# A change to a kernel

A Trainium2 kernel in raw Bass. Each change is traced through the code before it is run; then its result is given, and at the end why.

## The inputs

From the reference program:

~~~python
D_MODEL = 1024
BATCH = 1
SEQ = 256
DEPTH = 1
N_MIXERS = 2
EPS = 1e-5
CONV_WIDTH = 31
CONF_INNER = D_MODEL
SSM_EXPAND = 2
D_INNER = SSM_EXPAND * D_MODEL
SSM_HEAD_DIM = 64
SSM_HEADS = D_INNER // SSM_HEAD_DIM
SSM_GROUPS = 8
SSM_STATE = 128
SSM_CONV = 4
SSD_CHUNK = 128
SSM_CONV_DIM = D_INNER + 2 * SSM_GROUPS * SSM_STATE
SSM_IN_WIDTH = 2 * D_INNER + 2 * SSM_GROUPS * SSM_STATE + SSM_HEADS
N_EXPERTS = 32
TOP_K = 4
D_FF = D_MODEL
SWIGLU_LIMIT = 7.0
SWIGLU_ALPHA = 1.702
MOE_BLOCK = 256
kernel_name = 'hybrid_conformer_mamba2_moe_adaln'
~~~

The reference program's inputs, by name, type and shape:

~~~text
x: float32 [1, 256, 1024]
c: float32 [1, 1024]
ada_w: float32 [1, 1024, 6144]
ada_b: float32 [1, 6144]
mix_norm_g: float32 [1, 1024]
ffn_norm_g: float32 [1, 1024]
conf_pw1_w: float32 [1, 1024, 2048]
conf_pw1_b: float32 [1, 2048]
conf_dw_w: float32 [1, 31, 1024]
conf_dw_b: float32 [1, 1024]
conf_ln_g: float32 [1, 1024]
conf_ln_b: float32 [1, 1024]
conf_pw2_w: float32 [1, 1024, 1024]
conf_pw2_b: float32 [1, 1024]
ssm_in_w: float32 [0, 1024, 6176]
ssm_conv_w: float32 [0, 4, 4096]
ssm_conv_b: float32 [0, 4096]
ssm_dt_bias: float32 [0, 32]
ssm_a_log: float32 [0, 32]
ssm_d: float32 [0, 32]
ssm_norm_g: float32 [0, 2048]
ssm_out_w: float32 [0, 2048, 1024]
router_w: float32 [1, 1024, 32]
router_b: float32 [1, 32]
exp_w1: float32 [1, 32, 1024, 2048]
exp_b1: float32 [1, 32, 2048]
exp_w2: float32 [1, 32, 1024, 1024]
exp_b2: float32 [1, 32, 1024]
final_norm_g: float32 [1024]
~~~

## The kernel

This version passes the check below. Parts that the changes do not touch are left out, as marked.

~~~python
from contextlib import ExitStack
import concourse.bass as bass
from concourse import mybir
F32 = mybir.dt.float32
BF16 = mybir.dt.bfloat16
I32 = mybir.dt.int32
U32 = mybir.dt.uint32
ALU = mybir.AluOpType
ACT = mybir.ActivationFunctionType
AX = mybir.AxisListType
P = 128
EPS = 1e-5
LIMIT = 7.0
ALPHA = 1.702
TOP_K = 4
NARROW = 64
WIDE = 128
RING = 12
UNROLL = 2
PE_TAPS, PE_TAPS_LAST = 3, 9
POOL_TAPS, POOL_TAPS_LAST = 12, 10
DIAGS = PE_TAPS + PE_TAPS_LAST
def build_trunk(nc, x, c, ada_w, ada_b, mix_g, ffn_g, pw1_w, pw1_b, dw_w, dw_b, ln_g, ln_b,
                pw2_w, pw2_b, router_w, router_b, exp_w1, exp_b1, exp_w2, exp_b2, final_g, out):
    T, D = x.shape[1], x.shape[2]
    E = router_w.shape[2]
    F = exp_w2.shape[2]
    TAPS = dw_w.shape[1]
    PAD = TAPS - 1
    KT = D // P
    TT = T // P
    H = F // 2
    EXTRA = 8
    NCH = 12
    GROUPS = 3
# ... lines 36 to 41 left out
    CH_EXP = len(stream)
    assert E == 32 and T == 2 * WIDE and D == 1024 and NCH == RING and CH_EXP % RING == 0
    ctx = ExitStack()
    with ctx:
        def sb(name, shape, dt=F32):
            return ctx.enter_context(nc.sbuf_tensor(name, shape, dt))
        def sem(name):
            return ctx.enter_context(nc.semaphore(name))
        def share(t):
            on_pe = PE_TAPS_LAST if t == KT - 1 else PE_TAPS
            return on_pe, on_pe + (POOL_TAPS_LAST if t == KT - 1 else POOL_TAPS)
        diags_to = [sum(share(u)[0] for u in range(t + 1)) for t in range(KT)]
        def pairs(t):
            return (share(t)[1] - share(t)[0]) // 2
# ... lines 56 to 76 left out
        onehotT = sb("onehotT", [P, 2, TT, P])
# ... lines 78 to 81 left out
        xg = sb("xg", [P, 2, KT, WIDE])
        dwrow = xg[:, :, :, :].rearrange("p a k s -> p (a k s)")[0:TAPS, 0:D]
        act = sb("act", [P, F])
        actT = sb("actT", [P, 8, P])
        poolsum, products = (xg[:, 1 - n, :, :].rearrange("p (b n a) s -> p b n (a s)", b=2, n=2) for n in range(2))
        def pair(n):
            return products[:, n % 2, :, :]
        modrow = actT[:, 0:4, :].rearrange("p q c -> p (q c)")
        ysb = sb("ysb", [P, 2, H])
# ... lines 91 to 96 left out
        b1s = sb("b1s", [3 * E, 2 * F], BF16)
        b1f = sb("b1f", [E, 2 * F])[:, :]
        b2f = sb("b2f", [P, H])
        g2half = sb("g2half", [P, H])
        g2full = sb("g2full", [P, D])
# ... lines 102 to 105 left out
        ones_bf = sb("ones_bf", [P, P], BF16)
        before = sb("before", [P, P], BF16)
        pick = sb("pick", [P, 2, P])
        iota_n = sb("iota_n", [P, 2, NARROW])
        iota_w = sb("iota_w", [P, 2, WIDE])
        iota_e = sb("iota_e", [P, E])
        eps = sb("eps", [P, 1])
# ... lines 113 to 128 left out
        wide = sb("wide", [P, E + 2], I32)
# ... lines 130 to 134 left out
        bias_of = sb("bias_of", [3 * E, 2, WIDE], BF16)
# ... lines 136 to 138 left out
        first = sb("first", [P, E])
# ... lines 140 to 142 left out
        bank = [ctx.enter_context(nc.psum_tensor(f"bank{n}", [P, 512], F32)) for n in range(8)]
        S_PS = [bank[6:8], bank[4:6]]
# ... lines 145 to 170 left out
        y_ready, sc_done, acc_done, u_clamped, mid_act = (sem(n) for n in
            ("y_ready", "scattered", "accumulated", "u_clamped", "glu_product"))
# ... lines 173 to 176 left out
        def w_slot(n):
            return ring[:, n % RING, :]
        def chunk_in(n):
            return landed[n % RING], 16 * (n // RING + 1)
        def widths(eng, it):
            return [eng.value_load(wide[0:1, bass.ds(it * UNROLL + j, 1)], min_val=0, max_val=1)
                    for j in range(UNROLL + 2)]
        def either(eng, is_wide, emit):
            with eng.If(is_wide > 0):
                emit(True)
            with eng.Else():
                emit(False)
        @block.sync
        def _(sp):
            def row(v, at, k):
                sp.dma_start(vrow[at:at + k, :], v.rearrange("(r b) -> r b", b=P)).then_inc(s_vec, 16)
            sp.dma_start(acc[:, :, :], x[0].rearrange("(t p) d -> p t d", p=P)).then_inc(s_x, 16)
            row(c[0], C0, 8)
# ... lines 195 to 228 left out
            def expert(i, e):
                for q in range(NCH):
                    sp.wait_ge(used, i * NCH + (CH_EXP + q - RING + 1))
                    if q < KT:
                        dst = w_slot(q)
                        src = w1_rows[bass.ds(e, 1), q, :, :].rearrange("e p n -> (e p) n")
                    else:
                        dst = w_slot(q).rearrange("p (a n) -> p a n", a=2)
                        src = w2_rows[bass.ds(e, 1), q - KT, :, :, :].rearrange("e p a n -> (e p) a n")
                    sp.dma_start(dst, src).then_inc(landed[q], 16)
# ... lines 239 to 252 left out
        def _(pool):
            n = [0]
            def step(ins):
                n[0] += 1
                ins.then_inc(pool_s, 1)
            added = [0]
            step(pool.memset(ident[:, :], 0.0))
            step(pool.memset(pick[:, :, :], 0.0))
            step(pool.memset(before[:, :], 1.0))
            pool.wait_ge(pool_s, 3)
            pool.affine_select(out=ident[:, :], in_=ident[:, :], compare_op=ALU.not_equal, fill=1.0,
                               base=0, pattern=[[-1, P]], channel_multiplier=1).then_inc(s_const, 1)
            for r in range(2):
                pool.affine_select(out=pick[:, r, :], in_=pick[:, r, :], compare_op=ALU.not_equal, fill=1.0,
                                   base=-(64 + 32 * r), pattern=[[0, P]], channel_multiplier=1).then_inc(s_const, 1)
            pool.affine_select(out=before[:, :], in_=before[:, :], compare_op=ALU.is_gt, fill=0.0,
                               base=0, pattern=[[1, P]], channel_multiplier=-1).then_inc(s_const, 1)
            pool.iota(iota_w[:, :, :], pattern=[[WIDE, 2], [1, WIDE]], base=0, channel_multiplier=0,
                      allow_small_or_imprecise_dtypes=True).then_inc(s_const, 1)
            pool.iota(iota_n[:, :, :], pattern=[[0, 2], [1, NARROW]], base=0, channel_multiplier=0,
                      allow_small_or_imprecise_dtypes=True).then_inc(s_const, 1)
            pool.iota(iota_e[:, :], pattern=[[1, E]], base=0, channel_multiplier=0,
                      allow_small_or_imprecise_dtypes=True).then_inc(s_const, 1)
            for t in range(KT):
                sums = poolsum[:, t % 2, :, :]
                for m in range(1, pairs(t)):
                    pool.wait_ge(s_prod, 2 * (pairs_to[t] - (pairs(t) - 1 - m)))
                    if m > 1:
                        pool.wait_ge(g_added, added[0])
                    pool.tensor_tensor(sums, sums, pair(added[0]), ALU.add).then_inc(g_added, 1)
                    added[0] += 1
                pool.wait_ge(g_added, added[0])
                pool.tensor_tensor(sums[:, 0, :], sums[:, 0, :], sums[:, 1, :], ALU.add).then_inc(g_taps, 1)
            for b in (0, 2):
                t, d0 = b // 2, (b % 2) * 512
                pool.wait_ge(s_mid, b + 1)
                pool.tensor_tensor(hsplit[:, 2, t, d0:d0 + 512], rest[b], hsplit[:, 1, t, d0:d0 + 512],
                                   ALU.subtract).then_inc(s_lo, 1)
        @block.scalar
        def _(a):
            n = [0]
            def step(ins):
                n[0] += 1
                ins.then_inc(act_s, 1)
                return n[0]
# ... lines 298 to 305 left out
            def squares(lo, hi, src):
                return a.activation(scratch[:, lo:hi, :], src[:, lo:hi, :], ACT.Square)
# ... lines 308 to 311 left out
            def sqrt(k, b):
                a.wait_ge(p_st, k)
                a.wait_ge(s_const_v, 1)
                a.activation(root, bank[b][:, 0:T], ACT.Sqrt, bias=eps[:, 0:1]).then_inc(s_root, 1)
            sqrt(1, 6)
            def modrow_out(g):
                a.wait_ge(used, number["ada", g * KT + KT - 1] + 1)
                if g:
                    a.wait_ge(p_row, g)
                a.activation(modrow, bank[7][:, :], ACT.Copy).then_inc(s_row, 1)
            modrow_out(0)
            def diagonals(t):
                if t >= 2:
                    a.wait_ge(p_taps, t - 1)
                for m in range(share(t)[0]):
                    s = (t % 2) * PE_TAPS + m
                    a.activation(diag[:, s, :], ident[:, :], ACT.Copy,
                                 scale=dwcol[:, t * TAPS + m:t * TAPS + m + 1]).then_inc(s_diag, 1)
# ... lines 330 to 392 left out
            def high(b):
                t, d0 = b // 2, (b % 2) * 512
                a.wait_ge(p_h2, b + 1)
                a.activation(hsplit[:, 0, t, d0:d0 + 512], bank[1 + b][:, :], ACT.Copy).then_inc(s_hi, 1)
# ... lines 397 to 405 left out
            for t in range(TT):
                a.activation(prob[:, t, :], top[:, t, 0:TOP_K], ACT.Exp, bias=negm[:, t:t + 1],
                             accum_out=psum4[:, t:t + 1]).then_inc(s_prob, 1)
            def xg_out(cnt, b, w):
                a.wait_ge(xg_done, cnt)
                if w:
                    a.activation(xg[:, b, 0:4, :], bank[4][:, :].rearrange("p (k s) -> p k s", k=4), ACT.Copy)
                    a.activation(xg[:, b, 4:8, :], bank[5][:, :].rearrange("p (k s) -> p k s", k=4),
                                 ACT.Copy).then_inc(xg_ready, 1)
                else:
                    a.activation(xg[:, b, :, 0:NARROW], bank[4][:, :].rearrange("p (k s) -> p k s", k=KT),
                                 ACT.Copy).then_inc(xg_ready, 1)
            def oT_out(cnt, b):
                a.wait_ge(oT_done, cnt)
                a.activation(onehotT[:, b, :, :], bank[6][:, 0:TT * P].rearrange("p (t s) -> p t s", t=TT),
                             ACT.Copy).then_inc(oT_ready, 1)
            def sigmoids(i2, w):
                c = H if w else H // 2
                for h in range(2):
                    a.wait_ge(g_clamped, i2 + (h + 1))
                    a.activation(act[:, h * c:(h + 1) * c], g_lim[h][:, 0:c], ACT.Sigmoid,
                                 scale=ALPHA).then_inc(sig_ready, 1)
            def actT_out(i2, w):
                q = 4 if w else 2
                for h in range(2):
                    a.wait_ge(aT_done, i2 + (h + 1))
                    a.activation(actT[:, q * h:q * h + q, :],
                                 bank[5 - h][:, 0:q * P].rearrange("p (q s) -> p q s", q=q),
                                 ACT.Copy).then_inc(aT_ready, 1)
            def item(it, j, ws):
                i, i2 = it * UNROLL, it * (2 * UNROLL) + 2 * j
                either(a, ws[j + 1], lambda w: sigmoids(i2, w))
                either(a, ws[j + 2], lambda w: xg_out(i + (j + 2), 1 - j, w))
                oT_out(i + (j + 2), 1 - j)
                either(a, ws[j + 1], lambda w: actT_out(i2, w))
            a.wait_ge(s_tab, 1)
            w0 = a.value_load(wide[0:1, 1:2], min_val=0, max_val=1)
            oT_out(1, 0)
            either(a, w0, lambda w: xg_out(1, 0, w))
            with a.Fori(0, E // UNROLL) as it:
                ws = widths(a, it)
                for j in range(UNROLL):
                    item(it, j, ws)
            more = a.value_load(extras[0:1, 0:1], min_val=0, max_val=EXTRA)
            with a.If(more > 0):
                with a.Fori(0, more) as i:
                    with a.If(i > 0):
                        oT_out(i + (E + 1), 0)
                        xg_out(i + (E + 1), 0, True)
                    sigmoids(i * 2 + 2 * E, True)
                    actT_out(i * 2 + 2 * E, True)
            for t in range(TT):
                a.wait_ge(s_sum, 1)
                a.activation(ring[:, t, 0:D], acc[:, t, :], ACT.Square, accum_out=ssq[:, t:t + 1]).then_inc(s_ssq, 1)
# ... lines 460 to 464 left out
        def _(v):
            n = [0]
            def step(ins):
                n[0] += 1
                ins.then_inc(dve, 1)
                return n[0]
            def link(ins):
                v.wait_ge(dve, step(ins))
# ... lines 473 to 494 left out
            def rstd_out(k):
                v.wait_ge(s_root, k)
                v.reciprocal(rstd, root).then_inc(s_rstd, 1)
                v.wait_ge(s_rstd, k)
            def over_tiles(ap, k):
                return ap.unsqueeze(1).to_broadcast([P, k, T])
# ... lines 501 to 515 left out
            def modulation(g):
                v.wait_ge(p_row, g + 1)
                turned = bank[0][:, :].rearrange("p (q j r) -> p j q r", q=4, j=4)[:, :, :, 0]
                v.tensor_tensor(modcol[:, g, :].rearrange("p (j q) -> p j q", j=4), turned,
                                vcol[:, AB + 16 * g:AB + 16 * g + 16].rearrange("p (j q) -> p j q", j=4),
                                ALU.add).then_inc(s_mod, 1)
                v.wait_ge(s_mod, g + 1)
# ... lines 523 to 529 left out
            def gated(t):
                v.wait_ge(s_glu, t + 1)
                v.scalar_tensor_tensor(out=upad[:, t, PAD:], in0=bank[1 + t % 2][:, 0:T],
                                       scalar=vcol[:, PB1 + t:PB1 + t + 1], in1=glu[:, t % 2, :],
                                       op0=ALU.add, op1=ALU.mult).then_inc(s_u, 1)
# ... lines 535 to 554 left out
            def others_taps(t):
                v.wait_ge(p_taps, t + 1)
                link(v.tensor_tensor(conv[:, t, :], conv[:, t, :], bank[3 + t % 2][:, 0:T], ALU.add))
                v.wait_ge(g_taps, t + 1)
                v.tensor_tensor(conv[:, t, :], conv[:, t, :], poolsum[:, t % 2, 0, :], ALU.add).then_inc(s_conv, 1)
# ... lines 560 to 584 left out
            v.wait_ge(dve, n[0])
            for r in range(2):
                step(v.tensor_copy(g2half[64 * r:64 * r + 64, :], g2full[64 * r:64 * r + 64, r * H:(r + 1) * H]))
            for m in range(KT):
                v.wait_ge(s_y2, m + 1)
                v.tensor_tensor(xT[:, m, :], xT[:, m, :], glu[:, m % 2, :], ALU.add).then_inc(s_x2, 1)
            v.wait_ge(s_x2, KT)
# ... lines 592 to 624 left out
            def rest_of(b):
                t, d0 = b // 2, (b % 2) * 512
                v.wait_ge(s_hi, b + 1)
                v.tensor_tensor(rest[b], bank[1 + b][:, :], hsplit[:, 0, t, d0:d0 + 512], ALU.subtract
                                ).then_inc(s_rest, 1)
            def low(b):
                t, d0 = b // 2, (b % 2) * 512
                v.wait_ge(s_mid, b + 1)
                v.tensor_tensor(hsplit[:, 2, t, d0:d0 + 512], rest[b], hsplit[:, 1, t, d0:d0 + 512],
                                ALU.subtract).then_inc(s_lov, 1)
# ... lines 635 to 638 left out
                                        scalar=1.0, in1=mask[:, :, :], op0=ALU.add, op1=ALU.mult))
            link(v.tensor_scalar(slot[:, :, 0:E], slot[:, :, 0:E], -1.0, None, ALU.add))
            counts = bank[0][:, TT * E:TT * E + E]
            step(v.tensor_scalar(wide[:, 1:E + 1], counts, float(NARROW), None, ALU.is_gt))
            link(v.tensor_scalar(over[:, :], counts, float(WIDE), None, ALU.is_gt))
            link(v.tensor_reduce(most[:, :], over[:, :], AX.X, ALU.add))
            step(v.tensor_scalar(wide[:, E + 1:E + 2], most[:, :], 0.0, None, ALU.is_gt))
            v.tensor_copy(extras[:, :], most[:, :]).then_inc(s_tab, 1)
            rest_of(2)
            rest_of(3)
            v.wait_ge(s_tab, 1)
            def select(i, b, w, second=0):
                iota = iota_w[:, second, :] if w else iota_n[:, :, :].rearrange("p a s -> p (a s)")
                m = WIDE if w else NARROW
                for t in range(TT):
                    v.tensor_scalar(onehot[:, b, t, :], iota, slot[:, t, bass.ds(i, 1)], None,
                                    ALU.is_equal).then_inc(sel_ready, 1)
                    v.tensor_scalar(onehot_bf[:, b, t, 0:m], iota[:, 0:m], slot[:, t, bass.ds(i, 1)], None,
                                    ALU.is_equal).then_inc(sel_ready, 1)
                v.tensor_copy(bias_of[:, b, 0:m], bsel[:, bass.ds(i, 1)].to_broadcast([3 * E, m])
                              ).then_inc(sel_ready, 1)
            w0 = v.value_load(wide[0:1, 1:2], min_val=0, max_val=1)
            either(v, w0, lambda w: select(0, 0, w))
            low(1)
            low(3)
            v.wait_ge(s_prob, TT)
# ... lines 665 to 679 left out
            def take_b2():
                v.wait_ge(p_b2, 1)
                v.wait_ge(s_x2c, 4)
                for t in range(TT):
                    for r in range(2):
                        ins = v.tensor_tensor(acc[:, t, r * H:(r + 1) * H], acc[:, t, r * H:(r + 1) * H],
                                              S_PS[t][r][:, :], ALU.add)
                ins.then_inc(acc_done, 1)
            def accumulate(i2, i, t):
                v.wait_ge(sc_done, i2 + t + 1)
                for r in range(2):
                    ins = v.scalar_tensor_tensor(out=acc[:, t, r * H:(r + 1) * H], in0=S_PS[t][r][:, :],
                                                 scalar=gate[:, t, bass.ds(i, 1)],
                                                 in1=acc[:, t, r * H:(r + 1) * H], op0=ALU.mult, op1=ALU.add)
                ins.then_inc(acc_done, 1)
            def activations(i2, w):
                c = H if w else H // 2
                for h in range(2):
                    g_ps, u_ps = (bank[2 * h + n][:, :] if w else bank[n][:, h * c:(h + 1) * c] for n in range(2))
                    v.tensor_scalar(g_lim[h][:, 0:c], g_ps, LIMIT, None, ALU.min).then_inc(g_clamped, 1)
                    v.tensor_scalar(u_lim[h][:, 0:c], u_ps, LIMIT, -LIMIT, ALU.min, ALU.max).then_inc(u_clamped, 1)
                for h in range(2):
                    v.wait_ge(u_clamped, i2 + (h + 1))
                    v.wait_ge(g_clamped, i2 + (h + 1))
                    v.scalar_tensor_tensor(out=u_lim[h][:, 0:c], in0=u_lim[h][:, 0:c], scalar=1.0,
                                           in1=g_lim[h][:, 0:c], op0=ALU.add, op1=ALU.mult).then_inc(mid_act, 1)
                for h in range(2):
                    v.wait_ge(mid_act, i2 + (h + 1))
                    v.wait_ge(sig_ready, i2 + (h + 1))
                    v.tensor_tensor(act[:, h * c:(h + 1) * c], act[:, h * c:(h + 1) * c], u_lim[h][:, 0:c],
                                    ALU.mult).then_inc(act_ready, 1)
            def y_out(w):
                if w:
                    v.tensor_tensor(ysb[:, 0, :], bank[2][:, :], g2full[:, 0:H], ALU.mult)
                    v.tensor_tensor(ysb[:, 1, :], bank[3][:, :], g2full[:, H:], ALU.mult).then_inc(y_ready, 1)
                else:
                    v.tensor_tensor(ysb[:, 0, :], bank[2][:, :], g2half[:, :], ALU.mult).then_inc(y_ready, 1)
            def item(it, j, ws):
                i, i2 = it * UNROLL, it * (2 * UNROLL) + 2 * j
                ch = it * (UNROLL * NCH) + (CH_EXP + NCH * j)
                def select_next(w):
                    v.wait_ge(used, ch - 4)
                    select(i + (j + 1), 1 - j, w)
                either(v, ws[j + 2], select_next)
                for t in range(TT):
                    accumulate(i2, i + j, t)
                def middle(w):
                    v.wait_ge(used, ch + KT)
                    activations(i2, w)
                    v.wait_ge(used, ch + NCH)
                    y_out(w)
                either(v, ws[j + 1], middle)
            link(v.tensor_scalar(first[:, :], iota_e[:, :], -1.0, float(E), ALU.mult, ALU.add))
            link(v.tensor_tensor(first[:, :], first[:, :], over[:, :], ALU.mult))
# ... lines 734 to 749 left out
            with v.If(more > 0):
                with v.Fori(0, more) as i:
                    e = v.value_load(eidx[0:1, bass.ds(i, 1)], min_val=0, max_val=E - 1)
                    with v.If(i > 0):
                        select(e, 0, True, second=1)
                    v.wait_ge(used, i * NCH + (CH_EXP + E * NCH + KT))
                    activations(i * 2 + 2 * E, True)
                    v.wait_ge(used, i * NCH + (CH_EXP + E * NCH + NCH))
                    y_out(True)
                    for t in range(TT):
                        accumulate(i * 2 + (2 * E + 2), e + 1, t)
                    v.wait_ge(acc_done, i * 2 + (2 * E + 5))
# ... lines 762 to 774 left out
        def _(pe):
# ... lines 776 to 790 left out
            def mean(b, src, k):
                return mm(bank[b][:, 0:T], mean_of[:, :], src[:, k, :], start=(k == 0), stop=(k == KT - 1))
# ... lines 793 to 798 left out
            def ada(kk):
                g, k = kk // KT, kk % KT
                n = number["ada", kk]
                pe.wait_ge(*chunk_in(n))
                if k == 0 and g:
                    pe.wait_ge(s_row, g)
                for j in range(4):
                    ins = mm(bank[7][32 * j:32 * j + 32, :], cwide[:, k, :], w_slot(n)[:, 512 * j:512 * j + 512],
                             start=(k == 0), stop=(k == KT - 1))
                ins.then_inc(used, 1)
            def turn_row(g):
                pe.wait_ge(s_row, g + 1)
                if g:
                    pe.wait_ge(s_mod, g)
                for q in range(4):
                    ins = tr(bank[0][:, q * P:(q + 1) * P], modrow[:, q * P:(q + 1) * P], ident[:, :])
                ins.then_inc(p_row, 1)
# ... lines 816 to 821 left out
            def taps(t):
                pe.wait_ge(s_u, t + 1)
                pe.wait_ge(s_diag, diags_to[t])
                if t >= 2:
                    pe.wait_ge(s_conv, t - 1)
                last = share(t)[0] - 1
                for m in range(last + 1):
                    ins = mm(bank[3 + t % 2][:, 0:T], diag[:, (t % 2) * PE_TAPS + m, :], upad[:, t, m:m + T],
                             start=(m == 0), stop=(m == last))
                ins.then_inc(p_taps, 1)
# ... lines 832 to 916 left out
            def turn_onehot(b):
                for t in range(TT):
                    ins = tr(bank[6][:, t * P:(t + 1) * P], onehot[:, b, t, :], ident[:, :])
                ins.then_inc(oT_done, 1)
            def gather(b, w):
                m = WIDE if w else NARROW
                per = 512 // m
                for k in range(KT):
                    for part in range(3):
                        for t in range(TT):
                            ins = mm(bank[4 + k // per][:, k % per * m:(k % per + 1) * m],
                                     hsplit[:, part, t, k * P:(k + 1) * P], onehot_bf[:, b, t, 0:m],
                                     start=(part == 0 and t == 0), stop=(part == 2 and t == TT - 1))
                ins.then_inc(xg_done, 1)
            def scatter(b, w):
                for t in range(TT):
                    for r in range(2):
                        if w:
                            ins = mm(S_PS[t][r][:, :], onehotT[:, b, t, :], ysb[:, r, :], start=True, stop=True)
                        else:
                            ins = mm(S_PS[t][r][:, :], onehotT[64 * r:64 * r + 64, b, t, :],
                                     ysb[64 * r:64 * r + 64, 0, :], start=True, stop=True)
                    ins.then_inc(sc_done, 1)
            def arrived(i, q):
                pe.wait_ge(landed[q], i * 16 + 16 * (CH_EXP // RING + 1))
                return w_slot(q)
            def up_bias(b, w):
                for n in range(2):
                    for h in range(2):
                        m, dst = (WIDE, bank[2 * h + n][:, :]) if w else (NARROW, bank[n][64 * h:64 * h + 64, :])
                        mm(dst, bias_of[:, b, 0:m], b1s[:, n * F + h * H:n * F + (h + 1) * H],
                           start=True, stop=False)
            def up(i, b, w, ks):
                for k in ks:
                    wk = arrived(i, k)
                    for n in range(2):
                        for h in range(2):
                            m, dst = (WIDE, bank[2 * h + n][:, :]) if w else (NARROW, bank[n][64 * h:64 * h + 64, :])
                            ins = mm(dst, xg[:, b, k, 0:m], wk[:, n * F + h * H:n * F + (h + 1) * H],
                                     start=False, stop=(k == KT - 1))
                    ins.then_inc(used, 1)
            def down(i, i2, w):
                q = 4 if w else 2
                for h in range(2):
                    pe.wait_ge(act_ready, i2 + (h + 1))
                    for n in range(q):
                        ins = tr(bank[5 - h][:, n * P:(n + 1) * P], act[:, (h * q + n) * P:(h * q + n + 1) * P],
                                 ident[:, :])
                    ins.then_inc(aT_done, 1)
                pe.wait_ge(aT_ready, i2 + 1)
                for f in range(KT):
                    if f == q:
                        pe.wait_ge(aT_ready, i2 + 2)
                    wk = arrived(i, KT + f // 2) if f % 2 == 0 else wk
                    for r in range(2):
                        if w:
                            dst, lhsT = bank[2 + r][:, :], actT[:, f, :]
                        else:
                            dst, lhsT = bank[2][64 * r:64 * r + 64, :], actT[:, f % 4, 64 * (f // 4):64 * (f // 4) + 64]
                        ins = mm(dst, lhsT, wk[:, f % 2 * D + r * H:f % 2 * D + (r + 1) * H],
                                 start=(f == 0), stop=(f == KT - 1))
                    if f % 2:
                        ins.then_inc(used, 1)
            def item(it, j, ws):
                i, i2, b = it * UNROLL, it * (2 * UNROLL) + 2 * j, j
                i = i + j
                pe.wait_ge(xg_ready, i + 1)
                pe.wait_ge(oT_ready, i + 1)
                def first(w):
                    if w:
                        pe.wait_ge(y_ready, i + 1)
                    up_bias(b, w)
                    up(i, b, w, range(2))
                either(pe, ws[j + 1], first)
                pe.wait_ge(y_ready, i + 1)
                pe.wait_ge(acc_done, i2 + 1)
                either(pe, ws[j], lambda w: scatter(1 - b, w))
                either(pe, ws[j + 1], lambda w: up(i, b, w, range(2, KT)))
                pe.wait_ge(sel_ready, i * 5 + 10)
                pe.wait_ge(acc_done, i2 + 3)
                either(pe, ws[j + 2], lambda w: gather(1 - b, w))
                turn_onehot(1 - b)
                pe.wait_ge(xg_ready, i + 2)
                either(pe, ws[j + 1], lambda w: down(i, i2, w))
            pe.wait_ge(s_tab, 1)
            w0 = pe.value_load(wide[0:1, 1:2], min_val=0, max_val=1)
            pe.wait_ge(sel_ready, 5)
            turn_onehot(0)
            pe.wait_ge(s_lo, 2)
            pe.wait_ge(s_lov, 2)
            either(pe, w0, lambda w: gather(0, w))
            pe.wait_ge(s_gate, TT)
            for t in range(TT):
                ins = tr(bank[7][:, t * P:(t + 1) * P], gate4[:, t, :, :].rearrange("p r e -> p (r e)"), ident[:, :])
# ... lines 1011 to 1025 left out
            wl = pe.value_load(wide[0:1, E:E + 1], min_val=0, max_val=1)
            pe.wait_ge(y_ready, E + 1)
            pe.wait_ge(oT_ready, E + 1)
            pe.wait_ge(xg_ready, E + 1)
            pe.wait_ge(acc_done, 2 * E + 1)
            either(pe, wl, lambda w: scatter(1, w))
            more = pe.value_load(extras[0:1, 0:1], min_val=0, max_val=EXTRA)
            with pe.If(more > 0):
                with pe.Fori(0, more) as i:
                    with pe.If(i > 0):
                        pe.wait_ge(sel_ready, i * 5 + 5 * (E + 1))
                        pe.wait_ge(acc_done, i * 2 + (2 * E + 3))
                        turn_onehot(0)
                        gather(0, True)
                    pe.wait_ge(xg_ready, i + (E + 1))
                    pe.wait_ge(y_ready, i + (E + 1))
                    up_bias(0, True)
                    up(i + E, 0, True, range(KT))
                    pe.wait_ge(acc_done, i * 2 + (2 * E + 3))
                    down(i + E, i * 2 + 2 * E, True)
                    pe.wait_ge(y_ready, i + (E + 2))
                    pe.wait_ge(oT_ready, i + (E + 1))
                    scatter(0, True)
_INS = ["x", "c", "ada_w", "ada_b", "mix_norm_g", "ffn_norm_g", "conf_pw1_w", "conf_pw1_b", "conf_dw_w",
        "conf_dw_b", "conf_ln_g", "conf_ln_b", "conf_pw2_w", "conf_pw2_b", "router_w", "router_b",
        "exp_w1", "exp_b1", "exp_w2", "exp_b2", "final_norm_g"]
def kernel(**inputs):
# ... lines 1053 to 1057 left out
    for name in _INS:
        arr = np.ascontiguousarray(inputs[name])
        arrays[f"in_{name}"] = arr
        args.append(nc.dram_tensor(f"in_{name}", arr.shape, mybir.dt.from_np(arr.dtype), kind="ExternalInput").ap())
    out = nc.dram_tensor("out", inputs["x"].shape, F32, kind="ExternalOutput").ap()
# ... lines 1063 to 1066 left out
~~~

## The check

Each version is built for the chip and then run in the instruction-level simulator with its race detector on. The run must end, and the outputs must be finite and agree with the reference within bounds. A version can fail by a data race, a semaphore race, a deadlock, NaN or inf, wrong values, a read of memory that it has not written, or a refusal by the build. The simulator fills memory that was never written with NaN and refuses most reads of bytes that still belong to an earlier tile. The race detector takes semaphore waits and drains, with what follows from them, as order. Queue order serves between TensorE's matmuls and transposes, except in the row-tile case below; on another engine it does not order a compute instruction's write after an earlier compute instruction's read, whatever the distance. It also counts as data races, when nothing orders them, two engines on one PSUM bank and 32-partition quadrant, reads included; two matmuls from different row tiles of one tiling mode into one bank and quadrant; and two Pool instructions in which different Q7 cores both read or both write the same 16 partitions, the cores being counted from each operand's start partition. A wait on an engine's compute instruction covers its earlier compute instructions. Most reads of SBUF or PSUM bytes last written under another tensor's name are refused, padding included.

## Change 1, to the kernel above

~~~diff
--- before.py
+++ after.py
@@ -13,7 +13,7 @@
 LIMIT = 7.0
 ALPHA = 1.702
 TOP_K = 4
-NARROW = 64
+SMALL = 32
 WIDE = 128
 RING = 12
 UNROLL = 2
@@ -106,7 +106,8 @@
         ones_bf = sb("ones_bf", [P, P], BF16)
         before = sb("before", [P, P], BF16)
         pick = sb("pick", [P, 2, P])
-        iota_n = sb("iota_n", [P, 2, NARROW])
+        iota_n = sb("iota_n", [P, P // SMALL, SMALL])
+        g2quart = sb("g2quart", [P, D * SMALL // P])
         iota_w = sb("iota_w", [P, 2, WIDE])
         iota_e = sb("iota_e", [P, E])
         eps = sb("eps", [P, 1])
@@ -183,9 +184,15 @@
                     for j in range(UNROLL + 2)]
         def either(eng, is_wide, emit):
             with eng.If(is_wide > 0):
-                emit(True)
+                emit(WIDE)
             with eng.Else():
-                emit(False)
+                emit(SMALL)
+        def parts(m):
+            return 2 if m == WIDE else P // m
+        def span(m):
+            return D // parts(m)
+        def up_to(m, n, r):
+            return bank[2 * r + n][:, :] if m == WIDE else bank[n][m * r:m * r + m, 0:span(m)]
         @block.sync
         def _(sp):
             def row(v, at, k):
@@ -269,7 +276,7 @@
                                base=0, pattern=[[1, P]], channel_multiplier=-1).then_inc(s_const, 1)
             pool.iota(iota_w[:, :, :], pattern=[[WIDE, 2], [1, WIDE]], base=0, channel_multiplier=0,
                       allow_small_or_imprecise_dtypes=True).then_inc(s_const, 1)
-            pool.iota(iota_n[:, :, :], pattern=[[0, 2], [1, NARROW]], base=0, channel_multiplier=0,
+            pool.iota(iota_n[:, :, :], pattern=[[0, P // SMALL], [1, SMALL]], base=0, channel_multiplier=0,
                       allow_small_or_imprecise_dtypes=True).then_inc(s_const, 1)
             pool.iota(iota_e[:, :], pattern=[[1, E]], base=0, channel_multiplier=0,
                       allow_small_or_imprecise_dtypes=True).then_inc(s_const, 1)
@@ -406,27 +413,27 @@
             for t in range(TT):
                 a.activation(prob[:, t, :], top[:, t, 0:TOP_K], ACT.Exp, bias=negm[:, t:t + 1],
                              accum_out=psum4[:, t:t + 1]).then_inc(s_prob, 1)
-            def xg_out(cnt, b, w):
+            def xg_out(cnt, b, m):
                 a.wait_ge(xg_done, cnt)
-                if w:
+                if m == WIDE:
                     a.activation(xg[:, b, 0:4, :], bank[4][:, :].rearrange("p (k s) -> p k s", k=4), ACT.Copy)
                     a.activation(xg[:, b, 4:8, :], bank[5][:, :].rearrange("p (k s) -> p k s", k=4),
                                  ACT.Copy).then_inc(xg_ready, 1)
                 else:
-                    a.activation(xg[:, b, :, 0:NARROW], bank[4][:, :].rearrange("p (k s) -> p k s", k=KT),
+                    a.activation(xg[:, b, :, 0:m], bank[4][:, 0:KT * m].rearrange("p (k s) -> p k s", k=KT),
                                  ACT.Copy).then_inc(xg_ready, 1)
             def oT_out(cnt, b):
                 a.wait_ge(oT_done, cnt)
                 a.activation(onehotT[:, b, :, :], bank[6][:, 0:TT * P].rearrange("p (t s) -> p t s", t=TT),
                              ACT.Copy).then_inc(oT_ready, 1)
-            def sigmoids(i2, w):
-                c = H if w else H // 2
+            def sigmoids(i2, m):
+                c = 4 * m
                 for h in range(2):
                     a.wait_ge(g_clamped, i2 + (h + 1))
                     a.activation(act[:, h * c:(h + 1) * c], g_lim[h][:, 0:c], ACT.Sigmoid,
                                  scale=ALPHA).then_inc(sig_ready, 1)
-            def actT_out(i2, w):
-                q = 4 if w else 2
+            def actT_out(i2, m):
+                q = KT * m // WIDE // 2
                 for h in range(2):
                     a.wait_ge(aT_done, i2 + (h + 1))
                     a.activation(actT[:, q * h:q * h + q, :],
@@ -434,14 +441,14 @@
                                  ACT.Copy).then_inc(aT_ready, 1)
             def item(it, j, ws):
                 i, i2 = it * UNROLL, it * (2 * UNROLL) + 2 * j
-                either(a, ws[j + 1], lambda w: sigmoids(i2, w))
-                either(a, ws[j + 2], lambda w: xg_out(i + (j + 2), 1 - j, w))
+                either(a, ws[j + 1], lambda m: sigmoids(i2, m))
+                either(a, ws[j + 2], lambda m: xg_out(i + (j + 2), 1 - j, m))
                 oT_out(i + (j + 2), 1 - j)
-                either(a, ws[j + 1], lambda w: actT_out(i2, w))
+                either(a, ws[j + 1], lambda m: actT_out(i2, m))
             a.wait_ge(s_tab, 1)
             w0 = a.value_load(wide[0:1, 1:2], min_val=0, max_val=1)
             oT_out(1, 0)
-            either(a, w0, lambda w: xg_out(1, 0, w))
+            either(a, w0, lambda m: xg_out(1, 0, m))
             with a.Fori(0, E // UNROLL) as it:
                 ws = widths(a, it)
                 for j in range(UNROLL):
@@ -451,9 +458,9 @@
                 with a.Fori(0, more) as i:
                     with a.If(i > 0):
                         oT_out(i + (E + 1), 0)
-                        xg_out(i + (E + 1), 0, True)
-                    sigmoids(i * 2 + 2 * E, True)
-                    actT_out(i * 2 + 2 * E, True)
+                        xg_out(i + (E + 1), 0, WIDE)
+                    sigmoids(i * 2 + 2 * E, WIDE)
+                    actT_out(i * 2 + 2 * E, WIDE)
             for t in range(TT):
                 a.wait_ge(s_sum, 1)
                 a.activation(ring[:, t, 0:D], acc[:, t, :], ACT.Square, accum_out=ssq[:, t:t + 1]).then_inc(s_ssq, 1)
@@ -585,6 +592,9 @@
             v.wait_ge(dve, n[0])
             for r in range(2):
                 step(v.tensor_copy(g2half[64 * r:64 * r + 64, :], g2full[64 * r:64 * r + 64, r * H:(r + 1) * H]))
+            for r in range(parts(SMALL)):
+                at = slice(SMALL * r, SMALL * r + SMALL)
+                step(v.tensor_copy(g2quart[at, :], g2full[at, span(SMALL) * r:span(SMALL) * r + span(SMALL)]))
             for m in range(KT):
                 v.wait_ge(s_y2, m + 1)
                 v.tensor_tensor(xT[:, m, :], xT[:, m, :], glu[:, m % 2, :], ALU.add).then_inc(s_x2, 1)
@@ -639,7 +649,7 @@
                                         scalar=1.0, in1=mask[:, :, :], op0=ALU.add, op1=ALU.mult))
             link(v.tensor_scalar(slot[:, :, 0:E], slot[:, :, 0:E], -1.0, None, ALU.add))
             counts = bank[0][:, TT * E:TT * E + E]
-            step(v.tensor_scalar(wide[:, 1:E + 1], counts, float(NARROW), None, ALU.is_gt))
+            step(v.tensor_scalar(wide[:, 1:E + 1], counts, float(SMALL), None, ALU.is_gt))
             link(v.tensor_scalar(over[:, :], counts, float(WIDE), None, ALU.is_gt))
             link(v.tensor_reduce(most[:, :], over[:, :], AX.X, ALU.add))
             step(v.tensor_scalar(wide[:, E + 1:E + 2], most[:, :], 0.0, None, ALU.is_gt))
@@ -647,9 +657,8 @@
             rest_of(2)
             rest_of(3)
             v.wait_ge(s_tab, 1)
-            def select(i, b, w, second=0):
-                iota = iota_w[:, second, :] if w else iota_n[:, :, :].rearrange("p a s -> p (a s)")
-                m = WIDE if w else NARROW
+            def select(i, b, m, second=0):
+                iota = iota_w[:, second, :] if m == WIDE else iota_n[:, :, :].rearrange("p a s -> p (a s)")
                 for t in range(TT):
                     v.tensor_scalar(onehot[:, b, t, :], iota, slot[:, t, bass.ds(i, 1)], None,
                                     ALU.is_equal).then_inc(sel_ready, 1)
@@ -658,7 +667,7 @@
                 v.tensor_copy(bias_of[:, b, 0:m], bsel[:, bass.ds(i, 1)].to_broadcast([3 * E, m])
                               ).then_inc(sel_ready, 1)
             w0 = v.value_load(wide[0:1, 1:2], min_val=0, max_val=1)
-            either(v, w0, lambda w: select(0, 0, w))
+            either(v, w0, lambda m: select(0, 0, m))
             low(1)
             low(3)
             v.wait_ge(s_prob, TT)
@@ -692,10 +701,10 @@
                                                  scalar=gate[:, t, bass.ds(i, 1)],
                                                  in1=acc[:, t, r * H:(r + 1) * H], op0=ALU.mult, op1=ALU.add)
                 ins.then_inc(acc_done, 1)
-            def activations(i2, w):
-                c = H if w else H // 2
+            def activations(i2, m):
+                c = 4 * m
                 for h in range(2):
-                    g_ps, u_ps = (bank[2 * h + n][:, :] if w else bank[n][:, h * c:(h + 1) * c] for n in range(2))
+                    g_ps, u_ps = (bank[2 * h + n][:, :] if m == WIDE else bank[n][:, h * c:(h + 1) * c] for n in range(2))
                     v.tensor_scalar(g_lim[h][:, 0:c], g_ps, LIMIT, None, ALU.min).then_inc(g_clamped, 1)
                     v.tensor_scalar(u_lim[h][:, 0:c], u_ps, LIMIT, -LIMIT, ALU.min, ALU.max).then_inc(u_clamped, 1)
                 for h in range(2):
@@ -708,26 +717,27 @@
                     v.wait_ge(sig_ready, i2 + (h + 1))
                     v.tensor_tensor(act[:, h * c:(h + 1) * c], act[:, h * c:(h + 1) * c], u_lim[h][:, 0:c],
                                     ALU.mult).then_inc(act_ready, 1)
-            def y_out(w):
-                if w:
+            def y_out(m):
+                if m == WIDE:
                     v.tensor_tensor(ysb[:, 0, :], bank[2][:, :], g2full[:, 0:H], ALU.mult)
                     v.tensor_tensor(ysb[:, 1, :], bank[3][:, :], g2full[:, H:], ALU.mult).then_inc(y_ready, 1)
                 else:
-                    v.tensor_tensor(ysb[:, 0, :], bank[2][:, :], g2half[:, :], ALU.mult).then_inc(y_ready, 1)
+                    v.tensor_tensor(ysb[:, 0, 0:span(m)], bank[2][:, 0:span(m)], g2quart[:, :], ALU.mult
+                                    ).then_inc(y_ready, 1)
             def item(it, j, ws):
                 i, i2 = it * UNROLL, it * (2 * UNROLL) + 2 * j
                 ch = it * (UNROLL * NCH) + (CH_EXP + NCH * j)
-                def select_next(w):
+                def select_next(m):
                     v.wait_ge(used, ch - 4)
-                    select(i + (j + 1), 1 - j, w)
+                    select(i + (j + 1), 1 - j, m)
                 either(v, ws[j + 2], select_next)
                 for t in range(TT):
                     accumulate(i2, i + j, t)
-                def middle(w):
+                def middle(m):
                     v.wait_ge(used, ch + KT)
-                    activations(i2, w)
+                    activations(i2, m)
                     v.wait_ge(used, ch + NCH)
-                    y_out(w)
+                    y_out(m)
                 either(v, ws[j + 1], middle)
             link(v.tensor_scalar(first[:, :], iota_e[:, :], -1.0, float(E), ALU.mult, ALU.add))
             link(v.tensor_tensor(first[:, :], first[:, :], over[:, :], ALU.mult))
@@ -751,11 +761,11 @@
                 with v.Fori(0, more) as i:
                     e = v.value_load(eidx[0:1, bass.ds(i, 1)], min_val=0, max_val=E - 1)
                     with v.If(i > 0):
-                        select(e, 0, True, second=1)
+                        select(e, 0, WIDE, second=1)
                     v.wait_ge(used, i * NCH + (CH_EXP + E * NCH + KT))
-                    activations(i * 2 + 2 * E, True)
+                    activations(i * 2 + 2 * E, WIDE)
                     v.wait_ge(used, i * NCH + (CH_EXP + E * NCH + NCH))
-                    y_out(True)
+                    y_out(WIDE)
                     for t in range(TT):
                         accumulate(i * 2 + (2 * E + 2), e + 1, t)
                     v.wait_ge(acc_done, i * 2 + (2 * E + 5))
@@ -918,8 +928,7 @@
                 for t in range(TT):
                     ins = tr(bank[6][:, t * P:(t + 1) * P], onehot[:, b, t, :], ident[:, :])
                 ins.then_inc(oT_done, 1)
-            def gather(b, w):
-                m = WIDE if w else NARROW
+            def gather(b, m):
                 per = 512 // m
                 for k in range(KT):
                     for part in range(3):
@@ -928,35 +937,45 @@
                                      hsplit[:, part, t, k * P:(k + 1) * P], onehot_bf[:, b, t, 0:m],
                                      start=(part == 0 and t == 0), stop=(part == 2 and t == TT - 1))
                 ins.then_inc(xg_done, 1)
-            def scatter(b, w):
-                for t in range(TT):
-                    for r in range(2):
-                        if w:
+            def scatter(b, m):
+                if m == WIDE:
+                    for t in range(TT):
+                        for r in range(2):
                             ins = mm(S_PS[t][r][:, :], onehotT[:, b, t, :], ysb[:, r, :], start=True, stop=True)
-                        else:
-                            ins = mm(S_PS[t][r][:, :], onehotT[64 * r:64 * r + 64, b, t, :],
-                                     ysb[64 * r:64 * r + 64, 0, :], start=True, stop=True)
-                    ins.then_inc(sc_done, 1)
+                        ins.then_inc(sc_done, 1)
+                    return
+                per = parts(m) // 2
+                def piece(t, s):
+                    dst = S_PS[t][s // per][:, s % per * span(m):(s % per + 1) * span(m)]
+                    return mm(dst, onehotT[m * s:m * s + m, b, t, :], ysb[m * s:m * s + m, 0, 0:span(m)],
+                              start=True, stop=True)
+                piece(0, 0)
+                piece(0, 2)
+                piece(1, 1)
+                piece(1, 3)
+                piece(0, 1)
+                piece(0, 3).then_inc(sc_done, 1)
+                piece(1, 0)
+                piece(1, 2).then_inc(sc_done, 1)
             def arrived(i, q):
                 pe.wait_ge(landed[q], i * 16 + 16 * (CH_EXP // RING + 1))
                 return w_slot(q)
-            def up_bias(b, w):
+            def up_bias(b, m):
                 for n in range(2):
-                    for h in range(2):
-                        m, dst = (WIDE, bank[2 * h + n][:, :]) if w else (NARROW, bank[n][64 * h:64 * h + 64, :])
-                        mm(dst, bias_of[:, b, 0:m], b1s[:, n * F + h * H:n * F + (h + 1) * H],
-                           start=True, stop=False)
-            def up(i, b, w, ks):
+                    for r in range(parts(m)):
+                        at = n * F + r * span(m)
+                        mm(up_to(m, n, r), bias_of[:, b, 0:m], b1s[:, at:at + span(m)], start=True, stop=False)
+            def up(i, b, m, ks):
                 for k in ks:
                     wk = arrived(i, k)
                     for n in range(2):
-                        for h in range(2):
-                            m, dst = (WIDE, bank[2 * h + n][:, :]) if w else (NARROW, bank[n][64 * h:64 * h + 64, :])
-                            ins = mm(dst, xg[:, b, k, 0:m], wk[:, n * F + h * H:n * F + (h + 1) * H],
+                        for r in range(parts(m)):
+                            at = n * F + r * span(m)
+                            ins = mm(up_to(m, n, r), xg[:, b, k, 0:m], wk[:, at:at + span(m)],
                                      start=False, stop=(k == KT - 1))
                     ins.then_inc(used, 1)
-            def down(i, i2, w):
-                q = 4 if w else 2
+            def down(i, i2, m):
+                q = KT * m // WIDE // 2
                 for h in range(2):
                     pe.wait_ge(act_ready, i2 + (h + 1))
                     for n in range(q):
@@ -968,12 +987,11 @@
                     if f == q:
                         pe.wait_ge(aT_ready, i2 + 2)
                     wk = arrived(i, KT + f // 2) if f % 2 == 0 else wk
-                    for r in range(2):
-                        if w:
-                            dst, lhsT = bank[2 + r][:, :], actT[:, f, :]
-                        else:
-                            dst, lhsT = bank[2][64 * r:64 * r + 64, :], actT[:, f % 4, 64 * (f // 4):64 * (f // 4) + 64]
-                        ins = mm(dst, lhsT, wk[:, f % 2 * D + r * H:f % 2 * D + (r + 1) * H],
+                    at = f // (2 * q) * m
+                    for r in range(parts(m)):
+                        dst = bank[2 + r][:, :] if m == WIDE else bank[2][m * r:m * r + m, 0:span(m)]
+                        ins = mm(dst, actT[:, f % (2 * q), at:at + m],
+                                 wk[:, f % 2 * D + r * span(m):f % 2 * D + (r + 1) * span(m)],
                                  start=(f == 0), stop=(f == KT - 1))
                     if f % 2:
                         ins.then_inc(used, 1)
@@ -982,29 +1000,29 @@
                 i = i + j
                 pe.wait_ge(xg_ready, i + 1)
                 pe.wait_ge(oT_ready, i + 1)
-                def first(w):
-                    if w:
+                def first(m):
+                    if m == WIDE:
                         pe.wait_ge(y_ready, i + 1)
-                    up_bias(b, w)
-                    up(i, b, w, range(2))
+                    up_bias(b, m)
+                    up(i, b, m, range(2))
                 either(pe, ws[j + 1], first)
                 pe.wait_ge(y_ready, i + 1)
                 pe.wait_ge(acc_done, i2 + 1)
-                either(pe, ws[j], lambda w: scatter(1 - b, w))
-                either(pe, ws[j + 1], lambda w: up(i, b, w, range(2, KT)))
+                either(pe, ws[j], lambda m: scatter(1 - b, m))
+                either(pe, ws[j + 1], lambda m: up(i, b, m, range(2, KT)))
                 pe.wait_ge(sel_ready, i * 5 + 10)
                 pe.wait_ge(acc_done, i2 + 3)
-                either(pe, ws[j + 2], lambda w: gather(1 - b, w))
+                either(pe, ws[j + 2], lambda m: gather(1 - b, m))
                 turn_onehot(1 - b)
                 pe.wait_ge(xg_ready, i + 2)
-                either(pe, ws[j + 1], lambda w: down(i, i2, w))
+                either(pe, ws[j + 1], lambda m: down(i, i2, m))
             pe.wait_ge(s_tab, 1)
             w0 = pe.value_load(wide[0:1, 1:2], min_val=0, max_val=1)
             pe.wait_ge(sel_ready, 5)
             turn_onehot(0)
             pe.wait_ge(s_lo, 2)
             pe.wait_ge(s_lov, 2)
-            either(pe, w0, lambda w: gather(0, w))
+            either(pe, w0, lambda m: gather(0, m))
             pe.wait_ge(s_gate, TT)
             for t in range(TT):
                 ins = tr(bank[7][:, t * P:(t + 1) * P], gate4[:, t, :, :].rearrange("p r e -> p (r e)"), ident[:, :])
@@ -1028,7 +1046,7 @@
             pe.wait_ge(oT_ready, E + 1)
             pe.wait_ge(xg_ready, E + 1)
             pe.wait_ge(acc_done, 2 * E + 1)
-            either(pe, wl, lambda w: scatter(1, w))
+            either(pe, wl, lambda m: scatter(1, m))
             more = pe.value_load(extras[0:1, 0:1], min_val=0, max_val=EXTRA)
             with pe.If(more > 0):
                 with pe.Fori(0, more) as i:
@@ -1036,16 +1054,16 @@
                         pe.wait_ge(sel_ready, i * 5 + 5 * (E + 1))
                         pe.wait_ge(acc_done, i * 2 + (2 * E + 3))
                         turn_onehot(0)
-                        gather(0, True)
+                        gather(0, WIDE)
                     pe.wait_ge(xg_ready, i + (E + 1))
                     pe.wait_ge(y_ready, i + (E + 1))
-                    up_bias(0, True)
-                    up(i + E, 0, True, range(KT))
+                    up_bias(0, WIDE)
+                    up(i + E, 0, WIDE, range(KT))
                     pe.wait_ge(acc_done, i * 2 + (2 * E + 3))
-                    down(i + E, i * 2 + 2 * E, True)
+                    down(i + E, i * 2 + 2 * E, WIDE)
                     pe.wait_ge(y_ready, i + (E + 2))
                     pe.wait_ge(oT_ready, i + (E + 1))
-                    scatter(0, True)
+                    scatter(0, WIDE)
 _INS = ["x", "c", "ada_w", "ada_b", "mix_norm_g", "ffn_norm_g", "conf_pw1_w", "conf_pw1_b", "conf_dw_w",
         "conf_dw_b", "conf_ln_g", "conf_ln_b", "conf_pw2_w", "conf_pw2_b", "router_w", "router_b",
         "exp_w1", "exp_b1", "exp_w2", "exp_b2", "final_norm_g"]
~~~

### Trace

1. The diff, in order.
   - `NARROW = 64` becomes `SMALL = 32`.
   - `iota_n` becomes `[P, 4, 32]`; new `g2quart` is `[P, 256]` F32.
   - `either` now passes 128 or 32. New helpers are `parts`, `span` and `up_to`.
   - The Pool iota pattern becomes `[[0, 4], [1, 32]]`.
   - ScalarE: `xg_out` (bank 4, `xg`), `sigmoids` (`c = 4 * m`), `actT_out` (`q`), and callers.
   - VectorE: four copies into `g2quart`; threshold 32 in `wide`; `select`, `activations`, `y_out` and callers.
   - TensorE: `gather`, `scatter` (reordered pieces, banks 4 to 7, `sc_done`), `up_bias`, `up`, `down`, callers.

2. Helpers. For m=128, `parts` is 2, `span` is 512 and `up_to` gives `bank[2 * r + n]`. For m=32 they give 4, 256 and `bank[n][32r:32r+32, 0:256]`. Output partitions start at 0, 32, 64 and 96, all legal column tiles. The wide addresses equal the old ones: `at = n * F + r * 512`.

3. `g2quart`: who writes it before `y_out` reads it? Four copies cover partitions 32r..32r+31, with columns 256r..256r+255 of `g2full`. All 128 partitions and 256 columns are written. They sit after `v.wait_ge(dve, n[0])`, beside the passing `g2half` copies, and write a separate tensor. Their `step` increments enter `n[0]`, so later `link` waits, which ask for the running total, cover them. `iota_n` keeps its 512 bytes per partition, so growth is 1 KiB; the whole SBUF total cannot be formed from the printed lines.

4. Does one-hot selection reach all four replicas? `iota_n` flattened is 0..31 four times, so `onehot[:, b, t, :]` has 128 written columns. `onehot_bf` and `bias_of` write 0:32, and `gather` and `up_bias` read exactly 0:32. A small expert has a count of at most 32 by `float(SMALL)`, `ALU.is_gt`, so slots 0..31 suffice. `select` still makes 2+2+1 = 5 increments, matching `i * 5 + 10`.

5. `gather(32)`: `per = 16`, so k=0 writes bank 4 columns 0:32, k=3 columns 96:128, and k=7 columns 224:256. Each k finishes its six matmuls before the next `start`. The start clears bits in the bank but not data, as the Trainium skill states for PSUM, so finished columns survive. `xg_out` reads `0:KT * m`, which is 0:256. No unwritten PSUM is read.

6. `up_bias` and `up` at m=32: quadrant r of banks 0 and 1 holds token rows and F columns 256r..256r+255. Could the four `start=True` matmuls clear one another? They lie in different quadrants, and the zero region is bank times quadrant, so the groups are independent. Each contracts over its full operand rather than a 32-row piece: `bias_of` has 96 partitions and `xg` 128. These are column tiles with disjoint partitions.

7. `activations(32)`: c=128. h=0 reads bank columns 0:128 and h=1 reads 128:256, both written. `act` receives 0:256. `down` has q=1, so it transposes `act` 0:128 into bank 5 and 128:256 into bank 4. `actT_out` copies one block each into `actT` 0 and 1. The increments stay at two per item.

8. `down` indexing: F block f lies in part r=f//2, half f%2. The code takes `actT[:, f % 2, at:at+32]` with `at = f // 2 * 32`. For f=0 that is block 0, columns 0:32; for f=3, block 1, columns 32:64; for f=7, block 1, columns 96:128. The wait for the second half comes at `f == 1`, the first use of block 1. Weight columns are `f % 2 * D + 256r`. The result lands in bank 2, quadrant r, columns 0:256, and each group has its own quadrant. `y_out` writes `ysb[:, 0, 0:256]` from exactly those. For m=128, q=4 and `f // 8` is 0, so the old form holds.

9. `scatter(32)`, values first. `per = 2`; piece (t, s) contracts partitions 32s..32s+31 of `onehotT` and `ysb` and writes D columns 256s. That is `S_PS[t][s // 2]`, columns `s % 2 * 256`. All eight (t, s) pairs appear: (0,0), (0,2), (1,1), (1,3), (0,1), (0,3), (1,0), (1,2). The second `start` in a bank clears bits only, so the values would be right. `sc_done` rises after (0,3), when all four t=0 pieces have been issued, and again after (1,2).

10. Do the t=1 pieces issued early collide with VectorE or ScalarE in banks 4 and 5? At item i2 the `acc_done` wait asks for `i2 + 1`. `take_b2` gives 1 and each earlier item gives 2, so all earlier accumulates are finished. `xg_ready` at `i + 1` covers ScalarE's reads of bank 4 or 5, and `oT_ready` covers bank 6. While VectorE reads banks 6 and 7 for t=0, the remaining pieces write banks 4 and 5. No engine conflict appears.

11. Row tiles in `scatter(32)`. The contraction has 32 partitions, so the operand start sets the row tile:
   - (0,0): row 0, bank 6, columns 0:256.
   - (0,2): row 64, bank 7, columns 0:256.
   - (1,1): row 32, bank 4, columns 256:512.
   - (1,3): row 96, bank 5, columns 256:512.
   - (0,1): row 32, bank 6, columns 256:512.
   - (0,3): row 96, bank 7, columns 256:512.
   - (1,0): row 0, bank 4, columns 0:256.
   - (1,2): row 64, bank 5, columns 0:256.
   
   Every output has 128 partitions, hence all four quadrants. Bank 6 is written from row tiles 0 and 32, bank 7 from 64 and 96, and banks 4 and 5 likewise.

12. Is anything between (0,0) and (0,1) an order? The three instructions between them use rows 64, 32 and 96, none with row tile 0. No `wait_ge` stands inside `piece` or between the calls, and the `sc_done` increments are never waited for by TensorE there. Queue order serves except across row tiles of one tiling mode in one bank and quadrant, which is this case. The Trainium skill's PSUM page says different row tiles may not access one bank at the same time, that software must synchronise them, and that such writes raise the collision error; disjoint columns do not help. The TensorE page reports matmuls ending in program order, but that does not separate accesses of concurrent tiles. A spacing of four issues is no semaphore.

13. Did the old branch have this conflict? It wrote `S_PS[t][r]` from row tile 64r, so within the scatter each bank had one row tile only. That separation disappears when four row tiles share two banks per t.

14. Is the small branch reached? 256 tokens times `TOP_K = 4` over 32 experts averages 32 per expert. Unless every count is exactly 32, some lie below it; if all are 32 they are small as well. So `counts > 32` is false for at least one expert, and its scatter runs with m=32.

15. Left out: the lines defining `mm`, some setup and the tail; nothing printed suggests that they insert a wait inside `mm`. Weighing: indices, capacities, writers and semaphore totals agree, so neither wrong values nor a hang is expected first. The forecast is a data race between `piece(0, 0)` and `piece(0, 1)` in bank 6, with three sibling pairs. The remaining doubt is whether the distance of four matmuls is accepted as separation.

Verdict before the run: it fails with a data race (chance of passing: 23 in 100).

### Result

The version failed with a data race.

~~~text
PsumBankConflict: PSUM bank conflict (core 0): PE WRITE(bank6) and the earlier PE WRITE(bank6) both use PSUM bank 6, partitions 0-31, and nothing orders them: the earlier instruction is PE instruction #517 and engine PE is only synchronized with PE instructions through #492. PSUM collision: two Tensor Engine matmuls from different row tiles (stationary operands at SBUF partitions 0 and 32, tiling mode 32x128) write the same PSUM bank quadrant (partitions 0-127 and 0-127) without ordering. The PE array runs different row tiles of one tiling mode concurrently; on trn2 this is NRT error 1004 (PSUM_COLLISION) at 4 or more fp32 columns per matmul and silently wrong sums at 1-2 columns.
Prior Instruction I-2978 :  PE Matmult out=[dt.float32@bank6_set:[[512, 128], [1, 256]]] in=[dt.float32@ysb_set:[[1024, 32], [1, 256]], dt.float32@onehotT_set+256:[[512, 32], [1, 128]]] start_tensor_calc=True stop_tensor_calc=True tile_size=(32, 128) tile_position=(0, 0) 
Current Instruction I-2982 :  PE Matmult out=[dt.float32@bank6_set+256:[[512, 128], [1, 256]]] in=[dt.float32@ysb_set+32768:[[1024, 32], [1, 256]], dt.float32@onehotT_set+16640:[[512, 32], [1, 128]]] start_tensor_calc=True stop_tensor_calc=True tile_size=(32, 128) tile_position=(32, 0) 
~~~

## Trying a fix

Steps 11 and 12 found it: `piece(0, 0)` is I-2978 at `tile_position=(0, 0)`, `piece(0, 1)` is I-2982 at `(32, 0)`; both cover `bank6` on partitions 0-127. PE instruction #517 lies beyond #492, the last one synchronized.

~~~diff
--- before.py
+++ after.py
@@ -109,4 +109,5 @@
         iota_n = sb("iota_n", [P, P // SMALL, SMALL])
         g2quart = sb("g2quart", [P, D * SMALL // P])
+        in_half = sb("in_half", [P, 2])
         iota_w = sb("iota_w", [P, 2, WIDE])
         iota_e = sb("iota_e", [P, E])
@@ -596,4 +597,7 @@
                 at = slice(SMALL * r, SMALL * r + SMALL)
                 step(v.tensor_copy(g2quart[at, :], g2full[at, span(SMALL) * r:span(SMALL) * r + span(SMALL)]))
+                for h in range(2):
+                    step(v.tensor_scalar(in_half[at, h:h + 1], g2full[at, 0:1], 0.0, float(r % 2 == h),
+                                         ALU.mult, ALU.add))
             for m in range(KT):
                 v.wait_ge(s_y2, m + 1)
@@ -723,6 +727,9 @@
                     v.tensor_tensor(ysb[:, 1, :], bank[3][:, :], g2full[:, H:], ALU.mult).then_inc(y_ready, 1)
                 else:
-                    v.tensor_tensor(ysb[:, 0, 0:span(m)], bank[2][:, 0:span(m)], g2quart[:, :], ALU.mult
-                                    ).then_inc(y_ready, 1)
+                    for h in range(2):
+                        ins = v.scalar_tensor_tensor(out=ysb[:, 0, h * span(m):(h + 1) * span(m)],
+                                                     in0=bank[2][:, 0:span(m)], scalar=in_half[:, h:h + 1],
+                                                     in1=g2quart[:, :], op0=ALU.mult, op1=ALU.mult)
+                    ins.then_inc(y_ready, 1)
             def item(it, j, ws):
                 i, i2 = it * UNROLL, it * (2 * UNROLL) + 2 * j
@@ -945,17 +952,9 @@
                         ins.then_inc(sc_done, 1)
                     return
-                per = parts(m) // 2
-                def piece(t, s):
-                    dst = S_PS[t][s // per][:, s % per * span(m):(s % per + 1) * span(m)]
-                    return mm(dst, onehotT[m * s:m * s + m, b, t, :], ysb[m * s:m * s + m, 0, 0:span(m)],
-                              start=True, stop=True)
-                piece(0, 0)
-                piece(0, 2)
-                piece(1, 1)
-                piece(1, 3)
-                piece(0, 1)
-                piece(0, 3).then_inc(sc_done, 1)
-                piece(1, 0)
-                piece(1, 2).then_inc(sc_done, 1)
+                for t in range(TT):
+                    for r in range(2):
+                        at = slice(2 * m * r, 2 * m * r + 2 * m)
+                        ins = mm(S_PS[t][r][:, :], onehotT[at, b, t, :], ysb[at, 0, :], start=True, stop=True)
+                    ins.then_inc(sc_done, 1)
             def arrived(i, q):
                 pe.wait_ge(landed[q], i * 16 + 16 * (CH_EXP // RING + 1))
~~~

Each small scatter bank now has one row tile: 64 rows hold two replicas, and zeros in `ysb` keep their column ranges apart. `y_ready` and `sc_done` totals stay the same. `in_half` adds two floats per partition, and later `link` waits cover its writes. The zero products need finite operands, which `bank[2]` and `g2full` should hold. A left-out dependency or a second hidden fault in the 32-row path is the main remaining risk. Chance of passing: 82 in 100.

The patched version passed the check.

The run confirms that the 64-row contraction with zeroed halves runs without this race and with right values in the simulator; the patched version was not run on a chip. It cures the fault. It gives up the 32-row pieces of `scatter` and uses two VectorE instructions in small `y_out` instead of one; `up` and `down` keep the 32-row path. No run tested the hunks separately.

## Why change 1 failed

Queue order does not hold between two row tiles of one tiling mode writing one PSUM bank and quadrant, even at disjoint columns. The rule is in the stated check and the Trainium skill's PSUM page, which measured error 1004 at four or more fp32 columns; a piece here has 256, so a chip is exposed as well (this kernel was not run on one). Before the change, `S_PS[t][r]` was written from row tile `64 * r` alone within the narrow scatter.

The trace in hindsight. The forecast was right, and steps 11 and 12 decided it. Step 10 is false in one reason: `xg_ready` "covers ScalarE's reads of bank 4 or 5". It covers those of `xg_out`, but `actT_out` reads banks 5 and 4 after it on ScalarE. Those are closed by `pe.wait_ge(aT_ready, i2 + 2)` in the previous item's `down`, so the conclusion stands. The result settles step 15's doubt: the spacing of four issues is not accepted as order. Step 15's view of `mm` rests on left-out lines, though the message confirms that nothing orders this pair. The three sibling pairs follow from the printed lines but are not named by the message.

To carry over. When a matmul's contraction is cut into smaller partition pieces, list for each PSUM bank the row tile of every matmul that writes it. Writes from two different row tiles of one tiling mode into one bank and quadrant need an order that follows from a semaphore wait or a drain, whatever the columns or the issue distance.
